# A change to a kernel

A Trainium2 kernel in Tile for eight cores. Each change is traced through the code before it is run; then its result is given, and at the end why.

## The inputs

From the reference program:

~~~python
D_MODEL = 2048
BATCH = 1
SEQ = 256
DEPTH = 2
N_META = 16
EPS = 1e-6
ATT_HEADS = 8
QK_NOPE = 128
QK_ROPE = 64
V_DIM = 128
Q_LORA = 512
KV_LORA = 256
ROPE_THETA = 10000.0
Q_BLOCK = 128
ATT_WIDTH = ATT_HEADS * V_DIM
SSM_GROUP = 16
SSM_WIDTH = D_MODEL - ATT_WIDTH
SSM_GROUPS = SSM_WIDTH // SSM_GROUP
SSM_STATE = 64
DT_MIN = 1e-3
DT_MAX = 1e-1
MIX_WIDTH = ATT_WIDTH + SSM_WIDTH
IN_COLS = Q_LORA + KV_LORA + QK_ROPE + SSM_WIDTH
D_FF = 5632
N_EXPERTS = 8
TOP_K = 2
D_FF_EXPERT = 1408
N_DENSE = (DEPTH + 1) // 2
N_MOE = DEPTH // 2
kernel_name = "hybrid_mla_s5_moe_encoder"
F32 = jnp.float32
~~~

The reference program's inputs, by name, type and shape, before any split over the cores:

~~~text
x: bfloat16 [1, 256, 2048]
meta_tokens: bfloat16 [16, 2048]
mix_norm: bfloat16 [2, 2048]
w_in: bfloat16 [2, 2048, 1856]
q_norm: bfloat16 [2, 512]
w_uq: bfloat16 [2, 512, 1536]
kv_norm: bfloat16 [2, 256]
w_ukv: bfloat16 [2, 256, 2048]
ssm_lambda_re: bfloat16 [2, 2, 64, 64]
ssm_lambda_im: bfloat16 [2, 2, 64, 64]
ssm_log_step: bfloat16 [2, 2, 64]
ssm_b_re: bfloat16 [2, 2, 64, 64, 16]
ssm_b_im: bfloat16 [2, 2, 64, 64, 16]
ssm_c_re: bfloat16 [2, 2, 64, 16, 64]
ssm_c_im: bfloat16 [2, 2, 64, 16, 64]
ssm_d: bfloat16 [2, 1024]
ssm_w_glu: bfloat16 [2, 1024, 1024]
attn_out_norm: bfloat16 [2, 1024]
ssm_out_norm: bfloat16 [2, 1024]
w_out: bfloat16 [2, 2048, 2048]
ffn_norm: bfloat16 [2, 2048]
dense_w_gate: bfloat16 [1, 2048, 5632]
dense_w_up: bfloat16 [1, 2048, 5632]
dense_w_down: bfloat16 [1, 5632, 2048]
moe_router: bfloat16 [1, 2048, 8]
moe_w_gate: bfloat16 [1, 8, 2048, 1408]
moe_w_up: bfloat16 [1, 8, 2048, 1408]
moe_w_down: bfloat16 [1, 8, 1408, 2048]
final_norm: bfloat16 [2048]
~~~

## The kernel

This version passes the check below. Parts that the changes do not touch are left out, as marked.

~~~python
import math
import numpy as np
from concourse import mybir
import concourse.bass as bass
F16 = mybir.dt.float16
BF = mybir.dt.bfloat16
F32 = mybir.dt.float32
U16 = mybir.dt.uint16
ALU = mybir.AluOpType
AF = mybir.ActivationFunctionType
AX = mybir.AxisListType
L = 272
META = 16
EPS = 1e-6
G8 = [list(range(8))]
R1, R2, R3, S, P = 0, 45056, 90112, 114688, 136960
MAGIC = 12582912.0
TWO_PI = 6.283185
def input_shard_spec():
    c8 = ("core_a", "core_b", "hbm")
    return {
        "w_uq": (None, None, c8),
# ... lines 23 to 43 left out
def _rope_consts():
    inv = 10000.0 ** (-np.arange(0, 64, 2, dtype=np.float64) / 64)
    ang = inv[:, None] * np.arange(L, dtype=np.float64)[None, :]
    c, s = np.cos(ang), np.sin(ang)
    cs = np.concatenate([c, c, s, s], 0)
    cd = np.concatenate([c, c, c, c], 0)
    sd = np.concatenate([s, s, s, s], 0)
    return cs, cd, sd
def kernel(tc, ins, outs):
    nc = tc.nc
    out = outs[0]
    V, A, PE, GP, SP = nc.vector, nc.scalar, nc.tensor, nc.gpsimd, nc.sync
# ... lines 56 to 62 left out
    NT = np.stack([nE, nE, nF, nF]).reshape(1, -1).repeat(128, 0)
    NM = np.stack([nE, nF]).reshape(1, -1).repeat(128, 0)
# ... lines 65 to 70 left out
    c4 = np.concatenate([(kk_[:, None] < kk_[None, :]).astype(np.float16), np.ones((128, 128), np.float16), np.tile(kk_[None, :].astype(np.float16), (128, 1))], 1)
# ... lines 72 to 75 left out
    rows = np.arange(832)
# ... lines 77 to 85 left out
        for dup in range(2):
            sel[40 + j, dup * 64 + j] = 1
    for j in range(32):
        for dup in range(2):
# ... lines 90 to 92 left out
    with tc.manual_schedule(engines={mybir.EngineType.SP, mybir.EngineType.PE, mybir.EngineType.DVE, mybir.EngineType.Activation, mybir.EngineType.Pool}), tc.sbuf_pool(name="main", bufs=1) as pool, tc.psum_pool(name="ps", bufs=8) as pp:
        cnt = [0]
        def T(off, shape, dt, name):
            cnt[0] += 1
            return pool.tile(list(shape), dt, offset=off, name=f"{name}_{cnt[0]}", tag=f"{name}_{cnt[0]}")
        def PS():
            cnt[0] += 1
            return pp.tile([128, 512], F32, name="ps", tag="ps")
        def mm(o, l, r, st, sp):
            PE.matmul(o, lhsT=l, rhs=r, start=st, stop=sp)
        def warm(n):
            if not n:
                return
            wps = PS()
            for _ in range(n):
                mm(wps[:, :], I16[:], I16[:].unsqueeze(1).to_broadcast([128, 4, 128]), True, True)
        def xchg(dst, src, repeat=None, rearrange=None):
            with tc.collective(replica_groups=G8, shared_outs=[dst], sems=1) as cc:
                (recv,) = cc.sems
                inc = cc.remote_dma_broadcast_einops(dst.bitcast(U16), src.bitcast(U16), remote_sem=recv, repeat=repeat, rearrange=rearrange)
                cc.wait_inc(recv, inc, acquire=[dst])
        gdump = nc.dram_tensor("gdump", [16, 4], F16, kind="Internal")
        gcnt = [0]
        def gate(t):
            g = gcnt[0]
            gcnt[0] += 1
            SP.dma_start(out=gdump[g:g + 1, 0:2], in_=t)
        pof = [P + 57184]
        def small(shape, dt, name):
            n = int(np.prod(shape[1:])) * (4 if dt == F32 else 2)
            t = T(pof[0], shape, dt, name)
            pof[0] += (n + 31) // 32 * 32
            assert pof[0] <= 196608 - 512
            return t
# ... lines 127 to 129 left out
        lamt = T(R3 + 14336, [32, 2, 2, 64], BF, "lamt")
        ldt = small([128, 32], BF, "ldt")
        gm0 = small([128, 16], F32, "gm0")
        gb = T(R3 + 23680, [16, 128], BF, "gb")
        XS = R2 + 28672
# ... lines 135 to 138 left out
        SP.dma_start(out=xt[2][0:16, :], in_=ins["x"][0, 240:256, :])
        xq = T(R3 + 23040, [128, 256], BF, "xq")
        SP.dma_start(out=xq[:], in_=ins["x"][0, 240:256, :].rearrange("t (c f) -> (t c) f", c=8))
        A.dma_start(out=C2[:], in_=d_c2[:, :])
        A.dma_start(out=gb[:], in_=ins["mix_norm"][0].rearrange("(k p) -> k p", p=128))
        for i, nm in enumerate(("ssm_lambda_re", "ssm_lambda_im")):
            for dup in range(2):
                A.dma_start(out=lamt[:, i, dup, :], in_=ins[nm].rearrange("l d g p -> (l d g) p"))
        A.dma_start(out=ldt[:], in_=ins["ssm_log_step"].rearrange("l d g -> (l d g)").unsqueeze(0).to_broadcast([128, 32]))
        PH = C2[:, 0:4]
        NT4 = C2[:, 4:68].rearrange("p (tj d) -> p tj d", d=2)
        NM2 = C2[:, 68:100].rearrange("p (tj d) -> p tj d", d=2)
        RJ = C2[:, 100:135]
        SGN = C2[:, 135:136]
        HPI = C2[:, 136:137]
        MHALF = C2[:, 137:145]
        ident = C1[:, 0:128]
        CS = C1[:, 128:400]
        C3 = T(P + 1600, [128, 544], F32, "c3")
        COSD, SIND = C3[:, 0:272], C3[:, 272:544]
# ... lines 159 to 162 left out
        IBF = T(P + 4544, [128, 128], BF, "ibf")
        V.tensor_copy(IBF[:], ident)
        V.tensor_copy(I16[:], ident)
        H = T(P + 4800, [128, 2, L], F32, "h")
        smw = {}
        def load_win(l, part):
            w = smw.setdefault(l, {})
            if part == 0:
                w["win"] = T(S, [128, 16, 232], BF, "win")
            wi = ins["w_in"][l].rearrange("(k p) f -> p k f", p=128)
            for h in range(2):
                ks = slice(8 * h, 8 * h + 8)
                if part == 0:
                    SP.dma_start(out=w["win"][:, ks, 0:104], in_=wi[:, ks, bass.ds(pid * 104, 104)])
                else:
                    SP.dma_start(out=w["win"][:, ks, 104:232], in_=wi[:, ks, bass.ds(pid * 128 + 832, 128)])
# ... lines 179 to 191 left out
        def load_glu(l):
            w = smw[l]
            w["wglu"] = T(S + 15616, [128, 8, 128], BF, "wglu")
            SP.dma_start(out=w["wglu"][:], in_=ins["ssm_w_glu"][l].rearrange("(k p) f -> p k f", p=128))
            w["wout"] = T(S + 7424, [128, 16, 256], BF, "wout")
            for h in range(4):
                SP.dma_start(out=w["wout"][:, 4 * h:4 * h + 4, :], in_=ins["w_out"][l, 512 * h:512 * h + 512].rearrange("(k p) f -> p k f", p=128))
        rawt = [None] * 4
        def load_raw(i):
            nm = ("ssm_b_re", "ssm_b_im", "ssm_c_re", "ssm_c_im")[i]
            off = P + 36832 + 4096 * i if i < 2 else R3 + 14848 + 4096 * (i - 2)
            if i < 2:
                t = T(off, [32, 2, 1024], BF, "raw")
                for dup in range(2):
                    SP.dma_start(out=t[:, dup, :], in_=ins[nm].rearrange("l d g a b -> (l d g) (a b)"))
            else:
                t = T(off, [32, 16, 2, 64], BF, "raw")
                for dup in range(2):
                    SP.dma_start(out=t[:, :, dup, :], in_=ins[nm].rearrange("l d g a b -> (l d g) a b"))
            rawt[i] = t
        gsc = nc.dram_tensor("gsc", [2, 832], BF, kind="Internal")
# ... lines 213 to 224 left out
        def load_w0(k0, k1):
            for k in range(k0, k1):
                ksl = slice(128 * k, 128 * k + 128)
                SP.dma_start(out=W0[k // 8][:, k % 8, 0:704], in_=ins["dense_w_gate"][0, ksl, :])
                SP.dma_start(out=W0[k // 8][:, k % 8, 768:1408], in_=ins["dense_w_up"][0, ksl, 0:640])
        def load_w0_tail():
            for h in range(2):
                SP.dma_start(out=W0[h][:, :, 704:768], in_=ins["dense_w_up"][0, 1024 * h:1024 * h + 1024, 640:704].rearrange("(k p) f -> p k f", p=128))
# ... lines 233 to 236 left out
        mkb = small([128, 2], BF, "mkb")
        dtT = small([16, 2, 8], BF, "dtT")
        def load_prm():
            for l in range(2):
                SP.dma_start(out=prm_b[0:104, l, 0:1], in_=gsc[l, bass.ds(pid * 104, 104)].unsqueeze(1))
        def load_prm2():
            for l in range(2):
                SP.dma_start(out=prm_b[:, l, 1:2], in_=ins["attn_out_norm"][l].unsqueeze(1))
                SP.dma_start(out=prm_b[:, l, 2:3], in_=ins["ssm_out_norm"][l].unsqueeze(1))
                SP.dma_start(out=prm_b[:, l, 3:5], in_=ins["ffn_norm"][l].rearrange("(k p) -> p k", p=128))
                SP.dma_start(out=prm_b[:, l, 5:7], in_=ins["mix_norm"][l, bass.ds(pid * 256, 256)].rearrange("(k p) -> p k", p=128))
                SP.dma_start(out=dtT[:, l, :], in_=ins["ssm_d"][l].rearrange("(g c) -> c g", c=16))
# ... lines 249 to 262 left out
        def load_rest0():
            SP.dma_start(out=xo[0][0:16, :], in_=ins["meta_tokens"][:, bass.ds(pid * 256, 256)])
            SP.dma_start(out=xo[0][16:128, :], in_=ins["x"][0, 0:112, bass.ds(pid * 256, 256)])
            SP.dma_start(out=xo[1][:, :], in_=ins["x"][0, 112:240, bass.ds(pid * 256, 256)])
            SP.dma_start(out=xo[2][0:16, :], in_=ins["x"][0, 240:256, bass.ds(pid * 256, 256)])
            load_glu(0)
            SP.dma_start(out=wr[:], in_=ins["moe_router"][0, bass.ds(pid * 256, 256), :].rearrange("(k p) e -> p k e", p=128))
            SP.dma_start(out=e8[:], in_=d_e8[bass.ds(pid * 128, 128), :])
            load_prm2()
            load_w0(4, 16)
            load_w0_tail()
        lamT = small([128, 2, 32], F32, "lamT")
        RAW = T(R2 + 24576, [128, 4, 16, 32], F16, "RAW")
        dtv = small([128, 32], F32, "dtv")
        def ssm_lam():
            ps = PS()
            for i in range(2):
                mm(ps[:, 32 * i:32 * i + 32], lamt[:, i].rearrange("r a b -> r (a b)"), IBF[0:32, 0:32], True, True)
            mm(ps[:, 64:80], gb[:], IBF[0:16, 0:16], True, True)
            V.tensor_copy(lamT[:].rearrange("p a b -> p (a b)"), ps[:, 0:64])
            V.tensor_copy(gm0[:], ps[:, 64:80])
            A.activation(out=dtv[:], in_=ldt[:], func=AF.Exp)
        def ssm_raw(i):
            ps = PS()
            for c in range(16):
                if i < 2:
                    src = rawt[i][:].rearrange("r u (p c) -> r c (u p)", c=16)[:, c, :]
                else:
                    src = rawt[i][:, c].rearrange("r u p -> r (u p)")
                mm(ps[:, 32 * c:32 * c + 32], src, IBF[0:32, 0:32], True, True)
            A.copy(RAW[:, i].rearrange("p c r -> p (c r)"), ps[:])
        def build_ssm(l, B0, B):
            sl = slice(16 * l, 16 * l + 16)
            n = [0]
            def sm():
                n[0] += 64
                assert n[0] <= 1536
                return T(B0 + n[0] - 64, [128, 16], F32, "bs")
            def tt(o, a, b, op):
                V.tensor_tensor(out=o, in0=a, in1=b, op=op)
            def fl2(t):
                return t.rearrange("p a b -> p (a b)")
            ZA = B0 + 1536
# ... lines 306 to 310 left out
            def nfrac(o, a, t):
                V.tensor_scalar(out=t, in0=a, scalar1=MAGIC, scalar2=None, op0=ALU.add)
                V.scalar_tensor_tensor(out=o, in0=t, scalar=MAGIC, in1=a, op0=ALU.subtract, op1=ALU.subtract)
# ... lines 314 to 343 left out
            COS = T(P + 15776, [128, 16, 35], F32, "COS")
            SIN = T(P + 18016, [128, 16, 35], F32, "SIN")
            D0 = T(P + 20256, [128, 16, 35], F32, "D0")
            rcy = COS
            RE = GP if l else V
# ... lines 349 to 364 left out
            SE = GP
            def st(o, a, b, op):
                SE.tensor_tensor(out=o, in0=a, in1=b, op=op)
# ... lines 368 to 393 left out
            def pterm(o, ta, xa):
                tt(o, tT[:, ta].unsqueeze(2).to_broadcast(sh), xa.unsqueeze(1).to_broadcast(sh), ALU.mult)
            EG = T(ZA, [128, 8, 16, 16], F16, "EG")
            tmpb = T(ZA + 4096, [128, 8, 16, 16], F16, "tmpb")
            ET = T(P + 22496, [128, 16, 128], F16, "ET")
            Fm = T(P + 26592, [128, 8, 16, 16], F16, "Fm")
            F2 = T(P + 30688, [128, 128, 16], F16, "F2")
            M = T(P + 34784, [128, 8, 128], F16, "M")
# ... lines 402 to 426 left out
            KC = T(ZA, [128, 8, 240], F16, "KC")
# ... lines 428 to 448 left out
            for s in range(8 if l else 0):
                SP.dma_start(out=M[16 * s:16 * s + 16, :, :], in_=KC[0:16, :, (7 - s) * 16:(7 - s) * 16 + 128])
            yield
            for q in range(4):
                ps = PS()
                mm(ps[0:64, :], I16[:, 64:128], Fl[:, 512 * q:512 * q + 512], True, True)
                mm(ps[64:128, :], I16[:, 0:64], Fl[:, 512 * q:512 * q + 512], True, True)
                A.copy(F2l[:, 512 * q:512 * q + 512], ps[:])
            if l == 0:
                for q in range(4):
                    ps = PS()
                    for s in range(8):
                        mm(ps[:, 0:256].rearrange("p (j c) -> p j c", j=2), Z16[:, 112 - 16 * s:240 - 16 * s], KC[:, 2 * q:2 * q + 2, (7 - s) * 16:(7 - s) * 16 + 128], s == 0, s == 7)
                    A.copy(fl2(M[:, 2 * q:2 * q + 2]), ps[:, 0:256])
            B.update(F=Ff, F2=F2)
            yield
        def rs_tok(ms_src, n, name):
            r = T(misc(n * 4), [128, n], F32, name)
            V.tensor_scalar(out=r[:], in0=ms_src, scalar1=EPS, scalar2=None, op0=ALU.add)
            GP.tensor_tensor(out=r[:], in0=r[:], in1=MHALF[:, 0:n], op=ALU.pow)
            return r
        mof = [0]
        def misc(nbytes):
            nb = (nbytes + 31) // 32 * 32
            if mof[0] + nb > 1024:
                mof[0] = 0
            o = P + 50688 + mof[0]
            mof[0] += nb
            return o
        def rows_of(dst, cols, tts, doff, scale=None):
            diag = T(doff, [128, len(tts), 128], F32, "diag")
            V.tensor_tensor(out=diag[:], in0=ident.unsqueeze(1).to_broadcast([128, len(tts), 128]), in1=cols.unsqueeze(2).to_broadcast([128, len(tts), 128]), op=ALU.mult)
            ps = PS()
            w = tts[-1][1] - tts[0][0]
            for j, (a, b) in enumerate(tts):
                a0 = a - tts[0][0]
                mm(ps[:, a0:a0 + b - a], ones[0:b - a, :], diag[0:b - a, j, 0:b - a], True, True)
            A.copy(dst, ps[:, 0:w])
            return ps
        def part_ss(sqs, col, tts, base):
            ps = PS()
            for j, (a, b) in enumerate(tts):
                for i, s in enumerate(sqs):
                    mm(ps[0:b - a, j:j + 1], s[:, a - base:b - base], col, i == 0, i == len(sqs) - 1)
            return ps
        T0 = [(0, 128), (128, 256), (256, 272)]
        T1 = [(16, 144), (144, 272)]
        warm(8)
        ssm_lam()
        warm(4)
        B = {}
        bgen = build_ssm(0, R3, B)
        next(bgen)
        XT = T(P + 6976, [128, 16, L], BF, "xt0")
        win0 = smw[0]["win"]
        wg32 = T(R2 + 12288, [128, 16, 104], F32, "wg32")
        whi = T(R2 + 5312, [128, 16, 104], F16, "whi")
        wlo = T(R2 + 8640, [128, 16, 104], F16, "wlo")
        wu0 = T(R2 + 40960, [128, 16, 128], F16, "wu0")
        def xtr(k0, k1):
            for k in range(k0, k1):
                ps = PS()
                for j, (a, b) in enumerate(T0):
                    mm(ps[:, a:b], xt[j][0:b - a, 128 * k:128 * k + 128], IBF[0:b - a, 0:b - a], True, True)
                if k % 2 == 0:
                    V.tensor_copy(XT[:, k, :], ps[:, 0:L])
                else:
                    A.copy(XT[:, k, :], ps[:, 0:L])
# ... lines 517 to 521 left out
        def ssq(j):
            a, b = T0[j]
            if j == 2:
                A.activation(out=junk[:, 0:256], in_=xq[:], func=AF.Square, scale=2048.0 ** -0.5, accum_out=sq8[:])
                return
            A.activation(out=junk[0:b - a, :], in_=xt[j][0:b - a, :], func=AF.Square, scale=2048.0 ** -0.5, accum_out=ss0[0:b - a, j:j + 1])
        def wfold(h):
            ks = slice(8 * h, 8 * h + 8)
            gbc = lambda n: gm0[:, ks].unsqueeze(2).to_broadcast([128, 8, n])
            GP.tensor_tensor(out=wg32[:, ks], in0=win0[:, ks, 0:104], in1=gbc(104), op=ALU.mult)
            A.copy(whi[:, ks], wg32[:, ks])
        def ufold(h):
            ks = slice(8 * h, 8 * h + 8)
            gbc = lambda n: gm0[:, ks].unsqueeze(2).to_broadcast([128, 8, n])
            GP.tensor_tensor(out=wu0[:, ks], in0=win0[:, ks, 104:232], in1=gbc(128), op=ALU.mult)
        def wfold2(h):
            ks = slice(8 * h, 8 * h + 8)
            V.tensor_tensor(out=wlo[:, ks], in0=wg32[:, ks], in1=whi[:, ks], op=ALU.subtract)
        ssq(0)
        ssq(1)
        ssq(2)
        V.tensor_reduce(out=sel8[:], in_=ident.rearrange("p (t c) -> p t c", c=8), axis=AX.X, op=ALU.add)
        xtr(0, 16)
        mC0 = T(P + 51712, [128, 2 * L + 12], F16, "mC")
        GP.memset(mC0[:], 0.0)
        wfold(0)
        wfold(1)
        ps = PS()
        mm(ps[0:16, 0:1], sel8[:], sq8[:], True, True)
        V.tensor_copy(ss0[0:16, 2:3], ps[0:16, 0:1])
        rh0t = rs_tok(ss0[:], 3, "rh0")
        wfold2(0)
        wfold2(1)
        ufold(0)
        ufold(1)
        def prep0():
            V.tensor_copy(mkb[0:104, :], mkf[0:104, :])
            V.tensor_copy(prm[:, :, 0:1], prm_b[:, :, 0:1])
        def own_h():
            for m in range(2):
                ps = PS()
                for j, (a, b) in enumerate(T0):
                    mm(ps[:, a:b], xo[j][0:b - a, 128 * m:128 * m + 128], IBF[0:b - a, 0:b - a], True, True)
                A.copy(H[:, m, :], ps[:, 0:L])
        def send_A(l, gcol, q0, tts, hsq):
            w = L - q0
            n3 = len(tts)
            mA = T(P + 56064, [128, 2 * w + 2 * n3], F16, "mA")
            if n3 == 3:
                GP.memset(mA[:, 2 * w:], 0.0)
            for g in range(2):
                V.tensor_scalar(out=mA[:, g * w:(g + 1) * w], in0=H[:, g, q0:L], scalar1=prm[:, l, gcol + g:gcol + g + 1], scalar2=None, op0=ALU.mult)
            A.activation(out=hsq[:], in_=H[:, :, q0:L], func=AF.Square)
            ps = part_ss([hsq[:, 0], hsq[:, 1]], onec[:, 0:1], tts, q0)
            mv = mA[:, 2 * w:].bitcast(F32)
            for j, (a, b) in enumerate(tts):
                V.tensor_copy(mv[0:b - a, j:j + 1], ps[0:b - a, j:j + 1])
            XG = T(P + 6976, [128, 8, 2 * w + 2 * n3], F16, "XG")
            xchg(XG[:], mA[:], repeat="R p f -> S p R f")
            warm(10)
            ms = T(misc(12), [128, n3], F32, "msA")
            V.tensor_reduce(out=ms[:], in_=XG[:, :, 2 * w:].bitcast(F32).rearrange("p r c -> p c r"), axis=AX.X, op=ALU.add)
            r = rs_tok(ms[:], n3, "rA")
            return XG, r
        def mixer(l, get_x, rh, B, TA, W, loads, hooks):
            hk = lambda nm: hooks.get(nm, lambda: None)()
            q0 = 0 if l == 0 else META
            nq = L - q0
            tq = T0 if l == 0 else T1
            n3 = len(tq)
            XO = P + 6976
            nh = 1 if l else 2
            CW = nh * L
            psc, psu = PS(), PS()
            cws = [lambda k: W["win"][:, k, 0:104]] if l else [lambda k: whi[:, k, :], lambda k: wlo[:, k, :]]
            uw = (lambda k: W["win"][:, k, 104:232]) if l else (lambda k: wu0[:, k, :])
            Rh = T(TA + 14752, [128, L], F32, "Rh") if l else T(TA + 22272, [128, L], F32, "Rh")
            for k in range(16):
                mm(psc[0:104, 0:L], cws[0](k), get_x(k), k == 0, l == 1 and k == 15)
            rows_of(Rh[:], rh(), T0, TA + 19104)
            hk("rows")
            for cw in cws[1:]:
                for k in range(16):
                    mm(psc[0:104, 0:L], cw(k), get_x(k), False, k == 15)
            for k in range(8):
                mm(psu[:, 0:L], uw(k), get_x(k), k == 0, False)
            if l:
                mC = T(P + 51712, [128, CW + 12], F16, "mC")
                GP.memset(mC[:], 0.0)
            else:
                mC = mC0
            c32 = T(TA + 13120, [128, L], F32, "c32")
            V.tensor_tensor(out=c32[0:104, :], in0=psc[0:104, 0:L], in1=Rh[0:104, :], op=ALU.mult)
            sq = T(TA + 14208, [128, L], BF, "sqc")
            A.activation(out=sq[0:104, :], in_=c32[0:104, :], func=AF.Square)
            if l:
                V.tensor_scalar(out=mC[0:104, 0:L], in0=c32[0:104, :], scalar1=prm[0:104, l, 0:1], scalar2=None, op0=ALU.mult)
            else:
                cg = T(TA + 20640, [128, L], F32, "cg")
                V.tensor_scalar(out=cg[0:104, :], in0=c32[0:104, :], scalar1=prm[0:104, l, 0:1], scalar2=None, op0=ALU.mult)
                V.tensor_copy(mC[0:104, 0:L], cg[0:104, :])
                V.tensor_tensor(out=mC[0:104, L:2 * L], in0=cg[0:104, :], in1=mC[0:104, 0:L], op=ALU.subtract)
            ps = PS()
            for j, (a, b) in enumerate(T0):
                mm(ps[0:b - a, j:j + 1], sq[0:104, a:b], mkb[0:104, 1:2], True, True)
            for j, (a, b) in enumerate(tq):
                mm(ps[0:b - a, 3 + j:4 + j], sq[0:104, a:b], mkb[0:104, 0:1], True, True)
            mv = mC[:, CW:].bitcast(F32)
            V.tensor_copy(mv[:, 0:2], ps[:, 0:2])
            V.tensor_copy(mv[:, 3:5], ps[:, 3:5])
            V.tensor_copy(mv[0:16, 2:3], ps[0:16, 2:3])
            if len(tq) == 3:
                V.tensor_copy(mv[0:16, 5:6], ps[0:16, 5:6])
            CG = T(P + 36832, [128, 8, L + 12], F16, "CG") if l else T(R2 + 28672, [128, 8, CW + 12], F16, "CG")
            xchg(CG[:], mC[:], repeat="R p f -> S p R f")
            loads(0, CG[0:1, 0, 0:2])
            for k in range(8, 16):
                mm(psu[:, 0:L], uw(k), get_x(k), False, k == 15)
            hk("postC")
            def ssm():
                u16 = T(TA, [128, L], F16, "u16")
                V.tensor_tensor(out=u16[:], in0=psu[:, 0:L], in1=Rh[:], op=ALU.mult)
                ut = T(TA + 544, [34, 8, 8, 16], F16, "ut")
# ... lines 645 to 654 left out
                U = T(TA + 2592, [128, 8, 34], F16, "U")
# ... lines 656 to 704 left out
                y = psy[:, q0:L]
                w1 = T(TA + 3136, [128, nq], F32, "w1")
                w2 = T(TA + 4224, [128, nq], F32, "w2")
                g2 = T(TA + 12032, [128, nq], F32, "g2")
                A.activation(out=w1[:], in_=y, func=AF.Square)
                V.tensor_scalar(out=w1[:], in0=w1[:], scalar1=0.044715, scalar2=1.0, op0=ALU.mult, op1=ALU.add)
                V.tensor_tensor(out=w1[:], in0=w1[:], in1=y, op=ALU.mult)
                A.activation(out=w2[:], in_=w1[:], func=AF.Tanh, scale=math.sqrt(2.0 / math.pi))
                V.scalar_tensor_tensor(out=g2[:], in0=w2[:], scalar=1.0, in1=y, op0=ALU.add, op1=ALU.mult)
                mG = T(P + 52288, [128, nq], F16, "mG")
                A.activation(out=mG[:], in_=g2[:], func=AF.Copy, scale=0.5)
                GG = T(P + 41376, [128, 8, nq], F16, "GG")
                xchg(GG[:], mG[:], repeat="R p f -> S p R f")
                loads(1, GG[0:1, 0, 0:2])
                yield (g2, GG)
            def att():
                V.tensor_scalar(out=W["wq"][:, :, 192:224], in0=W["wq"][:, :, 160:192], scalar1=-1.0, scalar2=None, op0=ALU.mult)
# ... lines 722 to 769 left out
                PT = T(XO + 6752, [128, 3, nq], F16, "PT")
# ... lines 771 to 792 left out
                for i, (ka, kb) in enumerate(T0):
                    if i == 1:
                        V.tensor_copy(PT[0:kb - ka, i, :], pst[i][0:kb - ka, 0:nq])
                    else:
                        A.copy(PT[0:kb - ka, i, :], pst[i][0:kb - ka, 0:nq])
                pso = PS()
                for i, (ka, kb) in enumerate(T0):
                    mm(pso[:, 0:nq], Vv[0:kb - ka, i, :], PT[0:kb - ka, i, :], i == 0, i == 2)
                mO = T(P + 53408, [128, nq + 2 * n3], F16, "mO")
                GP.memset(mO[:, nq:], 0.0)
                sq2 = T(TA + 21728, [128, nq], BF, "sq2")
                A.activation(out=sq2[:], in_=pso[:, 0:nq], func=AF.Square)
                V.tensor_scalar(out=mO[:, 0:nq], in0=pso[:, 0:nq], scalar1=prm[:, l, 1:2], scalar2=None, op0=ALU.mult)
                ps = part_ss([sq2[:]], onec[:, 1:2], tq, q0)
                mv = mO[:, nq:].bitcast(F32)
                for j, (a, b) in enumerate(tq):
                    V.tensor_copy(mv[0:b - a, j:j + 1], ps[0:b - a, j:j + 1])
                OG = T(P + 36832, [128, 8, nq + 2 * n3], F16, "OG")
                xchg(OG[:], mO[:], repeat="R p f -> S p R f")
                yield OG
            gs, ga = ssm(), att()
            next(gs)
            hk("postU")
            next(ga)
            hk("att0")
            next(ga)
            hk("att0b")
            next(ga)
            next(gs)
            next(ga)
            next(ga)
            hk("att1")
            g2, GG = next(gs)
            next(ga)
            OG = next(ga)
            def glu():
                psg = PS()
                for k in range(8):
                    mm(psg[:, 0:nq], W["wglu"][:, k, :], GG[:, k, :], k == 0, k == 7)
                th = T(TA + 22272, [128, nq], F32, "th")
                A.activation(out=th[:], in_=psg[:, 0:nq], func=AF.Tanh, scale=0.5)
                V.scalar_tensor_tensor(out=g2[:], in0=th[:], scalar=1.0, in1=g2[:], op0=ALU.add, op1=ALU.mult)
                mS = T(P + 52832, [128, nq + 2 * n3], F16, "mS")
                GP.memset(mS[:, nq:], 0.0)
                sq3 = T(TA + 14208, [128, nq], BF, "sq3")
                A.activation(out=sq3[:], in_=g2[:], func=AF.Square, scale=0.25)
                V.tensor_scalar(out=mS[:, 0:nq], in0=g2[:], scalar1=prm[:, l, 2:3], scalar2=0.25, op0=ALU.mult, op1=ALU.mult)
                ps = part_ss([sq3[:]], onec[:, 1:2], tq, q0)
                mv = mS[:, nq:].bitcast(F32)
                for j, (a, b) in enumerate(tq):
                    V.tensor_copy(mv[0:b - a, j:j + 1], ps[0:b - a, j:j + 1])
                SG = T(P + 45728, [128, 8, nq + 2 * n3], F16, "SG")
                xchg(SG[:], mS[:], repeat="R p f -> S p R f")
                warm(6)
                return SG
            SG = glu()
            def omm(pw, buf, kb0, m):
                for k in range(8):
                    mm(pw[m][:, 0:nq], W["wout"][:, kb0 + k, 128 * m:128 * m + 128], buf[:, k, 0:nq], k == 0, k == 7)
            def orow(buf, ro):
                ms = T(misc(12), [128, n3], F32, "ms")
                V.tensor_reduce(out=ms[:], in_=buf[:, :, nq:].bitcast(F32).rearrange("p r c -> p c r"), axis=AX.X, op=ALU.add)
                r = rs_tok(ms[:], n3, "rs")
                R = T(ro, [128, nq], F32, "R")
                rows_of(R[:], r[:], tq, TA + 19104)
                return R
            def oadd(pw, R, m):
                t = T(TA + 3136 + 1088 * m, [128, nq], F32, "wo")
                V.tensor_tensor(out=t[:], in0=pw[m][:, 0:nq], in1=R[:], op=ALU.mult)
                V.tensor_tensor(out=H[:, m, q0:L], in0=H[:, m, q0:L], in1=t[:], op=ALU.add)
            po, pz = [PS(), PS()], [PS(), PS()]
            omm(po, OG, 0, 0)
            omm(po, OG, 0, 1)
            RO = orow(OG, TA + 16928)
            oadd(po, RO, 0)
            oadd(po, RO, 1)
            omm(pz, SG, 8, 0)
            omm(pz, SG, 8, 1)
            RS = orow(SG, TA + 18016)
            oadd(pz, RS, 0)
            oadd(pz, RS, 1)
        def glu_hid(pg, pu, R, R05, n, hid_out, i, base, rows=128):
            a = T(base, [128, n], F32, "ga")
            b = T(base + 1088, [128, n], F32, "gb")
            t = T(base + 2176 + 1088 * (i % 2), [128, n], F32, "gt")
            V.tensor_tensor(out=a[0:rows], in0=pg, in1=R[0:rows], op=ALU.mult)
            V.tensor_tensor(out=b[0:rows], in0=pu, in1=R05[0:rows], op=ALU.mult)
            A.activation(out=t[0:rows], in_=a[0:rows], func=AF.Tanh, scale=0.5)
            V.scalar_tensor_tensor(out=t[0:rows], in0=t[0:rows], scalar=1.0, in1=a[0:rows], op0=ALU.add, op1=ALU.mult)
            V.tensor_tensor(out=hid_out, in0=t[0:rows], in1=b[0:rows], op=ALU.mult)
        def loads0(step, t):
            if step == 0:
                gate(t)
                load_rest0()
        def rows0():
            prep0()
            next(bgen)
        def postC0():
            next(bgen)
            next(bgen)
        def postU0():
            for i in range(4):
                ssm_raw(i)
        def nx():
            next(bgen)
        def nx2():
            next(bgen)
            next(bgen)
            warm(6)
            next(bgen)
        def att1():
            for _ in bgen:
                pass
            A.activation(out=sq8[:], in_=sq8[:], func=AF.Exp)
            V.tensor_copy(prm[:, :, 1:8], prm_b[:, :, 1:8])
            own_h()
        mixer(0, lambda k: XT[:, k, :], lambda: rh0t[:], B, R2, smw[0], loads0, {"rows": rows0, "postC": postC0, "postU": postU0, "att0": nx2, "att0b": nx, "att1": att1})
        hsq = T(R2 + 23360, [128, 2, L], BF, "hsq")
        XG, rA = send_A(0, 3, 0, T0, hsq)
        gate(XG[0:1, 0, 0:2])
        DD = T(R3, [128, 6, 2048], BF, "DD")
# ... lines 914 to 922 left out
        MG = [T(R2 + 22528 * i, [128, 8, 1408], BF, "MG") for i in range(2)]
        MU = [T(R1 + 22528 * i, [128, 8, 1408], BF, "MU") for i in range(2)]
        def load_moe(t, nm, k0, k1):
            for k in range(k0, k1):
                SP.dma_start(out=t[k // 8][:, k % 8, :], in_=ins[nm][0, 0, 128 * k:128 * k + 128, :])
        B1 = {}
        bgen = build_ssm(1, R2 + 28672, B1)
        RF = T(P + 49024, [128, L], F32, "RF")
        rows_of(RF[:], rA[:], T0, R2 + 19104)
        load_moe(MG, "moe_w_gate", 0, 8)
        hid = T(P + 45728, [128, 6, L], F16, "hid0")
        GP.memset(hid[64:128, 5, :], 0.0)
        next(bgen)
        next(bgen)
        wsel = lambda k: (W0[k // 8], k % 8)
        xk = lambda k: XG[:, k // 2, (k % 2) * L:(k % 2 + 1) * L]
        for f in range(5):
            pg, pu = PS(), PS()
            for o, w in ((pg, 0), (pu, 768)):
                for k in range(16):
                    t, kk = wsel(k)
                    mm(o[:, 0:L], t[:, kk, w + 128 * f:w + 128 * f + 128], xk(k), k == 0, k == 15)
            glu_hid(pg[:, 0:L], pu[:, 0:L], RF, RF, L, hid[:, f, :], f, P + 51712)
            next(bgen)
            if f == 1:
                next(bgen)
        pg = PS()
        for k in range(16):
# ... lines 951 to 972 left out
                mm(ps[:, 0:L], I16[:], dst[m][:, r, :], r == 0, r == 7)
            V.tensor_tensor(out=H[:, m, :], in0=H[:, m, :], in1=ps[:, 0:L], op=ALU.add)
        NQ = 256
        hsq = T(R3 + 23360, [128, 2, L], BF, "hsq")
        XG1, rA1 = send_A(1, 5, 0, T0, hsq)
        gate(XG1[0:1, 0, 0:2])
        load_moe(MG, "moe_w_gate", 12, 16)
        def loads1(step, t):
            gate(t)
            if step == 0:
                load_moe(MU, "moe_w_up", 0, 16)
# ... lines 984 to 989 left out
        V.tensor_tensor(out=wrg[:], in0=wr[:], in1=prm[:, 1, 3:5].unsqueeze(2).to_broadcast([128, 2, 8]), op=ALU.mult)
# ... lines 991 to 993 left out
        hsq = T(R3 + 23360, [128, 2, NQ], BF, "hsq")
        A.activation(out=hsq[:], in_=H[:, :, META:L], func=AF.Square)
# ... lines 996 to 1019 left out
        def Q(shape, dt, name):
            n = int(np.prod(shape[1:])) * (2 if dt in (F16, BF) else 4)
            t = T(qo[0], shape, dt, name)
            qo[0] += (n + 31) // 32 * 32
            assert qo[0] <= P + 28640
            return t
        lgm = Q([128, 2, 9], F32, "lgm")
        V.tensor_reduce(out=lgm[:].rearrange("p j c -> p (j c)"), in_=XT2[:, :, 512:548].bitcast(F32).rearrange("p r c -> p c r"), axis=AX.X, op=ALU.add)
        rr = rs_tok(lgm[:, :, 8], 2, "rr")
        lg = Q([128, 2, 8], F32, "lg")
        V.tensor_tensor(out=lg[:], in0=lgm[:, :, 0:8], in1=rr[:].unsqueeze(2).to_broadcast([128, 2, 8]), op=ALU.mult)
# ... lines 1031 to 1034 left out
        V.tensor_tensor(out=lo8[:], in0=lg[:], in1=e8[:].unsqueeze(1).to_broadcast([128, 2, 8]), op=ALU.mult)
        lo = Q([128, 2], F32, "lo")
        V.tensor_reduce(out=lo[:], in_=lo8[:], axis=AX.X, op=ALU.add)
        mask = Q([128, 2], F32, "mask")
        V.tensor_tensor(out=mask[:], in0=lo[:], in1=m8[:, :, 1], op=ALU.is_ge)
# ... lines 1040 to 1048 left out
        V.tensor_tensor(out=mr[:], in0=mask[:], in1=rr[:], op=ALU.mult)
        pos = Q([128, 4], F32, "pos")
        V.tensor_copy(pos[:, 0:3], psp[:, 0:3])
        ST = T(P + 19872, [128, 2, 128], F16, "ST")
        SG_ = T(P + 20896, [128, 2, 128], F16, "SGt")
        S2 = T(P + 20384, [128, 2, 128], F16, "S2")
        XA = T(P + 45728, [128, 16, 128], F16, "XA")
        hid = T(P + 24576, [128, 11, 128], F16, "hid1")
        Y = T(P + 15776, [128, 2048], F16, "Y")
# ... lines 1058 to 1064 left out
        V.tensor_tensor(out=ga[:, :, 0], in0=m8[:, :, 1], in1=m8[:, :, 0], op=ALU.subtract)
        V.tensor_tensor(out=ga[:, :, 1], in0=lo[:], in1=m8[:, :, 0], op=ALU.subtract)
        A.activation(out=ga[:], in_=ga[:], func=AF.Exp)
        go = Q([128, 2], F32, "go")
        V.tensor_scalar(out=go[:], in0=ga[:, :, 0], scalar1=2.0, scalar2=2.0, op0=ALU.mult, op1=ALU.add)
        V.reciprocal(out=go[:], in_=go[:])
        V.tensor_tensor(out=go[:], in0=go[:], in1=ga[:, :, 1], op=ALU.mult)
        V.tensor_tensor(out=go[:], in0=go[:], in1=mask[:], op=ALU.mult)
        def moe_gather():
            for q in range(4):
                ps = PS()
                for i in range(4):
                    k = 4 * q + i
                    for j in range(2):
                        mm(ps[:, 128 * i:128 * i + 128], XT2[:, k // 2, 256 * j + 128 * (k % 2):256 * j + 128 * (k % 2) + 128], ST[:, j, :], j == 0, j == 1)
                o = XA[:, 4 * q:4 * q + 4, :].rearrange("p a b -> p (a b)")
                if q % 2 == 0:
                    V.tensor_copy(o, ps[:])
                else:
                    A.copy(o, ps[:])
        def moe_s2():
            for j in range(2):
                V.tensor_scalar(out=SG_[:, j, :], in0=IOTA, scalar1=pos[:, j:j + 1], scalar2=go[:, j:j + 1], op0=ALU.is_equal, op1=ALU.mult)
            ps = PS()
            for j in range(2):
                mm(ps[:, 128 * j:128 * j + 128], SG_[:, j, :], I16[:], True, True)
            A.copy(S2[:].rearrange("p j t -> p (j t)"), ps[:, 0:256])
# ... lines 1092 to 1144 left out
        V.tensor_tensor(out=hf[:], in0=pf[:].rearrange("p (m t) -> p m t", m=16), in1=gf[:].unsqueeze(2).to_broadcast([128, 16, 32]), op=ALU.mult)
        sqf = T(P + 17984, [128, 16, 32], BF, "sqf")
        A.activation(out=sqf[:].rearrange("p m t -> p (m t)"), in_=pf[:], func=AF.Square)
# ... lines 1148 to 1151 left out
        pso = PS()
# ... lines 1153 to 1159 left out
        V.tensor_scalar(out=mF[:], in0=pso[:], scalar1=rf[:, 0:1], scalar2=None, op0=ALU.mult)
        FG = T(P + 6976, [128, 8, 512], BF, "FG")
# ... lines 1162 to 1166 left out
~~~

## The check

Each version is built for the chip and then run in the instruction-level simulator with its race detector on. The run must end, and the outputs must be finite and agree with the reference within bounds. A version can fail by a data race, a semaphore race, a deadlock, NaN or inf, wrong values, a read of memory that it has not written, or a refusal by the build. The simulator fills memory that was never written with NaN and refuses most reads of bytes that still belong to an earlier tile. Tile gives a tile its slot at its first write; tiles of one tag take their slots in the order in which the code first writes them, while other ready work may be reordered; a deadlock over slots is found when the kernel is built. The race detector takes semaphore waits and drains, with what follows from them, as order. Queue order serves between TensorE's matmuls and transposes, except in the row-tile case below; on another engine it does not order a compute instruction's write after an earlier compute instruction's read, whatever the distance. It also counts as data races, when nothing orders them, two engines on one PSUM bank and 32-partition quadrant, reads included; two matmuls from different row tiles of one tiling mode into one bank and quadrant; and two Pool instructions in which different Q7 cores both read or both write the same 16 partitions, the cores being counted from each operand's start partition. A wait on an engine's compute instruction covers its earlier compute instructions. Most reads of SBUF or PSUM bytes last written under another tensor's name are refused, padding included.

## Change 1, to the kernel above

~~~diff
--- before.py
+++ after.py
@@ -139,12 +139,11 @@
         SP.dma_start(out=xt[2][0:16, :], in_=ins["x"][0, 240:256, :])
         xq = T(R3 + 23040, [128, 256], BF, "xq")
         SP.dma_start(out=xq[:], in_=ins["x"][0, 240:256, :].rearrange("t (c f) -> (t c) f", c=8))
+        for i, nm in enumerate(("ssm_lambda_re", "ssm_lambda_im")):
+            A.dma_start(out=lamt[:, i, 0, :], in_=ins[nm].rearrange("l d g p -> (l d g) p"))
+        A.dma_start(out=ldt[:], in_=ins["ssm_log_step"].rearrange("l d g -> (l d g)").unsqueeze(0).to_broadcast([128, 32]))
         A.dma_start(out=C2[:], in_=d_c2[:, :])
         A.dma_start(out=gb[:], in_=ins["mix_norm"][0].rearrange("(k p) -> k p", p=128))
-        for i, nm in enumerate(("ssm_lambda_re", "ssm_lambda_im")):
-            for dup in range(2):
-                A.dma_start(out=lamt[:, i, dup, :], in_=ins[nm].rearrange("l d g p -> (l d g) p"))
-        A.dma_start(out=ldt[:], in_=ins["ssm_log_step"].rearrange("l d g -> (l d g)").unsqueeze(0).to_broadcast([128, 32]))
         PH = C2[:, 0:4]
         NT4 = C2[:, 4:68].rearrange("p (tj d) -> p tj d", d=2)
         NM2 = C2[:, 68:100].rearrange("p (tj d) -> p tj d", d=2)
@@ -276,11 +275,10 @@
         dtv = small([128, 32], F32, "dtv")
         def ssm_lam():
             ps = PS()
+            V.tensor_copy(lamt[:, :, 1, :], lamt[:, :, 0, :])
             for i in range(2):
                 mm(ps[:, 32 * i:32 * i + 32], lamt[:, i].rearrange("r a b -> r (a b)"), IBF[0:32, 0:32], True, True)
-            mm(ps[:, 64:80], gb[:], IBF[0:16, 0:16], True, True)
             V.tensor_copy(lamT[:].rearrange("p a b -> p (a b)"), ps[:, 0:64])
-            V.tensor_copy(gm0[:], ps[:, 64:80])
             A.activation(out=dtv[:], in_=ldt[:], func=AF.Exp)
         def ssm_raw(i):
             ps = PS()
@@ -454,6 +452,7 @@
                 mm(ps[0:64, :], I16[:, 64:128], Fl[:, 512 * q:512 * q + 512], True, True)
                 mm(ps[64:128, :], I16[:, 0:64], Fl[:, 512 * q:512 * q + 512], True, True)
                 A.copy(F2l[:, 512 * q:512 * q + 512], ps[:])
+            yield
             if l == 0:
                 for q in range(4):
                     ps = PS()
@@ -489,13 +488,13 @@
             ps = PS()
             for j, (a, b) in enumerate(tts):
                 for i, s in enumerate(sqs):
-                    mm(ps[0:b - a, j:j + 1], s[:, a - base:b - base], col, i == 0, i == len(sqs) - 1)
+                    mm(ps[:, j:j + 1], s[:, a - base:a - base + 128], col, i == 0, i == len(sqs) - 1)
             return ps
         T0 = [(0, 128), (128, 256), (256, 272)]
         T1 = [(16, 144), (144, 272)]
         warm(8)
         ssm_lam()
-        warm(4)
+        warm(5)
         B = {}
         bgen = build_ssm(0, R3, B)
         next(bgen)
@@ -541,6 +540,9 @@
         ssq(1)
         ssq(2)
         V.tensor_reduce(out=sel8[:], in_=ident.rearrange("p (t c) -> p t c", c=8), axis=AX.X, op=ALU.add)
+        ps = PS()
+        mm(ps[:, 0:16], gb[:], IBF[0:16, 0:16], True, True)
+        V.tensor_copy(gm0[:], ps[:, 0:16])
         xtr(0, 16)
         mC0 = T(P + 51712, [128, 2 * L + 12], F16, "mC")
         GP.memset(mC0[:], 0.0)
@@ -549,6 +551,7 @@
         ps = PS()
         mm(ps[0:16, 0:1], sel8[:], sq8[:], True, True)
         V.tensor_copy(ss0[0:16, 2:3], ps[0:16, 0:1])
+        warm(4)
         rh0t = rs_tok(ss0[:], 3, "rh0")
         wfold2(0)
         wfold2(1)
@@ -568,14 +571,13 @@
             n3 = len(tts)
             mA = T(P + 56064, [128, 2 * w + 2 * n3], F16, "mA")
             if n3 == 3:
-                GP.memset(mA[:, 2 * w:], 0.0)
+                GP.memset(hsq[:, :, L:384], 0.0)
             for g in range(2):
                 V.tensor_scalar(out=mA[:, g * w:(g + 1) * w], in0=H[:, g, q0:L], scalar1=prm[:, l, gcol + g:gcol + g + 1], scalar2=None, op0=ALU.mult)
-            A.activation(out=hsq[:], in_=H[:, :, q0:L], func=AF.Square)
+            A.activation(out=hsq[:, :, 0:w], in_=H[:, :, q0:L], func=AF.Square)
             ps = part_ss([hsq[:, 0], hsq[:, 1]], onec[:, 0:1], tts, q0)
             mv = mA[:, 2 * w:].bitcast(F32)
-            for j, (a, b) in enumerate(tts):
-                V.tensor_copy(mv[0:b - a, j:j + 1], ps[0:b - a, j:j + 1])
+            V.tensor_copy(mv, ps[:, 0:n3])
             XG = T(P + 6976, [128, 8, 2 * w + 2 * n3], F16, "XG")
             xchg(XG[:], mA[:], repeat="R p f -> S p R f")
             warm(10)
@@ -595,7 +597,7 @@
             psc, psu = PS(), PS()
             cws = [lambda k: W["win"][:, k, 0:104]] if l else [lambda k: whi[:, k, :], lambda k: wlo[:, k, :]]
             uw = (lambda k: W["win"][:, k, 104:232]) if l else (lambda k: wu0[:, k, :])
-            Rh = T(TA + 14752, [128, L], F32, "Rh") if l else T(TA + 22272, [128, L], F32, "Rh")
+            Rh = T(TA + 22272, [128, L], F32, "Rh")
             for k in range(16):
                 mm(psc[0:104, 0:L], cws[0](k), get_x(k), k == 0, l == 1 and k == 15)
             rows_of(Rh[:], rh(), T0, TA + 19104)
@@ -605,6 +607,8 @@
                     mm(psc[0:104, 0:L], cw(k), get_x(k), False, k == 15)
             for k in range(8):
                 mm(psu[:, 0:L], uw(k), get_x(k), k == 0, False)
+            sq = T(TA + 14208, [128, 384], BF, "sqc")
+            GP.memset(sq[:, L:], 0.0)
             if l:
                 mC = T(P + 51712, [128, CW + 12], F16, "mC")
                 GP.memset(mC[:], 0.0)
@@ -612,8 +616,7 @@
                 mC = mC0
             c32 = T(TA + 13120, [128, L], F32, "c32")
             V.tensor_tensor(out=c32[0:104, :], in0=psc[0:104, 0:L], in1=Rh[0:104, :], op=ALU.mult)
-            sq = T(TA + 14208, [128, L], BF, "sqc")
-            A.activation(out=sq[0:104, :], in_=c32[0:104, :], func=AF.Square)
+            A.activation(out=sq[0:104, 0:L], in_=c32[0:104, :], func=AF.Square)
             if l:
                 V.tensor_scalar(out=mC[0:104, 0:L], in0=c32[0:104, :], scalar1=prm[0:104, l, 0:1], scalar2=None, op0=ALU.mult)
             else:
@@ -623,15 +626,11 @@
                 V.tensor_tensor(out=mC[0:104, L:2 * L], in0=cg[0:104, :], in1=mC[0:104, 0:L], op=ALU.subtract)
             ps = PS()
             for j, (a, b) in enumerate(T0):
-                mm(ps[0:b - a, j:j + 1], sq[0:104, a:b], mkb[0:104, 1:2], True, True)
+                mm(ps[:, j:j + 1], sq[0:104, a:a + 128], mkb[0:104, 1:2], True, True)
             for j, (a, b) in enumerate(tq):
-                mm(ps[0:b - a, 3 + j:4 + j], sq[0:104, a:b], mkb[0:104, 0:1], True, True)
+                mm(ps[:, 3 + j:4 + j], sq[0:104, a:a + 128], mkb[0:104, 0:1], True, True)
             mv = mC[:, CW:].bitcast(F32)
-            V.tensor_copy(mv[:, 0:2], ps[:, 0:2])
-            V.tensor_copy(mv[:, 3:5], ps[:, 3:5])
-            V.tensor_copy(mv[0:16, 2:3], ps[0:16, 2:3])
-            if len(tq) == 3:
-                V.tensor_copy(mv[0:16, 5:6], ps[0:16, 5:6])
+            V.tensor_copy(mv[:, 0:3 + n3], ps[:, 0:3 + n3])
             CG = T(P + 36832, [128, 8, L + 12], F16, "CG") if l else T(R2 + 28672, [128, 8, CW + 12], F16, "CG")
             xchg(CG[:], mC[:], repeat="R p f -> S p R f")
             loads(0, CG[0:1, 0, 0:2])
@@ -710,9 +709,9 @@
                 V.tensor_scalar(out=w1[:], in0=w1[:], scalar1=0.044715, scalar2=1.0, op0=ALU.mult, op1=ALU.add)
                 V.tensor_tensor(out=w1[:], in0=w1[:], in1=y, op=ALU.mult)
                 A.activation(out=w2[:], in_=w1[:], func=AF.Tanh, scale=math.sqrt(2.0 / math.pi))
+                mG = T(P + 52288, [128, nq], F16, "mG")
+                V.scalar_tensor_tensor(out=mG[:], in0=w2[:], scalar=1.0, in1=y, op0=ALU.add, op1=ALU.mult)
                 V.scalar_tensor_tensor(out=g2[:], in0=w2[:], scalar=1.0, in1=y, op0=ALU.add, op1=ALU.mult)
-                mG = T(P + 52288, [128, nq], F16, "mG")
-                A.activation(out=mG[:], in_=g2[:], func=AF.Copy, scale=0.5)
                 GG = T(P + 41376, [128, 8, nq], F16, "GG")
                 xchg(GG[:], mG[:], repeat="R p f -> S p R f")
                 loads(1, GG[0:1, 0, 0:2])
@@ -799,14 +798,14 @@
                 for i, (ka, kb) in enumerate(T0):
                     mm(pso[:, 0:nq], Vv[0:kb - ka, i, :], PT[0:kb - ka, i, :], i == 0, i == 2)
                 mO = T(P + 53408, [128, nq + 2 * n3], F16, "mO")
-                GP.memset(mO[:, nq:], 0.0)
-                sq2 = T(TA + 21728, [128, nq], BF, "sq2")
-                A.activation(out=sq2[:], in_=pso[:, 0:nq], func=AF.Square)
+                sq2 = T(TA + 21728, [128, 384], BF, "sq2")
+                if n3 == 3:
+                    GP.memset(sq2[:, nq:], 0.0)
+                A.activation(out=sq2[:, 0:nq], in_=pso[:, 0:nq], func=AF.Square)
                 V.tensor_scalar(out=mO[:, 0:nq], in0=pso[:, 0:nq], scalar1=prm[:, l, 1:2], scalar2=None, op0=ALU.mult)
                 ps = part_ss([sq2[:]], onec[:, 1:2], tq, q0)
                 mv = mO[:, nq:].bitcast(F32)
-                for j, (a, b) in enumerate(tq):
-                    V.tensor_copy(mv[0:b - a, j:j + 1], ps[0:b - a, j:j + 1])
+                V.tensor_copy(mv, ps[:, 0:n3])
                 OG = T(P + 36832, [128, 8, nq + 2 * n3], F16, "OG")
                 xchg(OG[:], mO[:], repeat="R p f -> S p R f")
                 yield OG
@@ -819,7 +818,9 @@
             hk("att0b")
             next(ga)
             next(gs)
+            hk("rot")
             next(ga)
+            hk("att1b")
             next(ga)
             hk("att1")
             g2, GG = next(gs)
@@ -830,45 +831,48 @@
                 for k in range(8):
                     mm(psg[:, 0:nq], W["wglu"][:, k, :], GG[:, k, :], k == 0, k == 7)
                 th = T(TA + 22272, [128, nq], F32, "th")
-                A.activation(out=th[:], in_=psg[:, 0:nq], func=AF.Tanh, scale=0.5)
+                A.activation(out=th[:], in_=psg[:, 0:nq], func=AF.Tanh, scale=0.25)
                 V.scalar_tensor_tensor(out=g2[:], in0=th[:], scalar=1.0, in1=g2[:], op0=ALU.add, op1=ALU.mult)
                 mS = T(P + 52832, [128, nq + 2 * n3], F16, "mS")
-                GP.memset(mS[:, nq:], 0.0)
-                sq3 = T(TA + 14208, [128, nq], BF, "sq3")
-                A.activation(out=sq3[:], in_=g2[:], func=AF.Square, scale=0.25)
+                sq3 = T(TA + 14208, [128, 384], BF, "sq3")
+                if n3 == 3:
+                    GP.memset(sq3[:, nq:], 0.0)
+                A.activation(out=sq3[:, 0:nq], in_=g2[:], func=AF.Square, scale=0.25)
                 V.tensor_scalar(out=mS[:, 0:nq], in0=g2[:], scalar1=prm[:, l, 2:3], scalar2=0.25, op0=ALU.mult, op1=ALU.mult)
                 ps = part_ss([sq3[:]], onec[:, 1:2], tq, q0)
                 mv = mS[:, nq:].bitcast(F32)
-                for j, (a, b) in enumerate(tq):
-                    V.tensor_copy(mv[0:b - a, j:j + 1], ps[0:b - a, j:j + 1])
+                V.tensor_copy(mv, ps[:, 0:n3])
                 SG = T(P + 45728, [128, 8, nq + 2 * n3], F16, "SG")
                 xchg(SG[:], mS[:], repeat="R p f -> S p R f")
-                warm(6)
                 return SG
             SG = glu()
             def omm(pw, buf, kb0, m):
                 for k in range(8):
                     mm(pw[m][:, 0:nq], W["wout"][:, kb0 + k, 128 * m:128 * m + 128], buf[:, k, 0:nq], k == 0, k == 7)
-            def orow(buf, ro):
-                ms = T(misc(12), [128, n3], F32, "ms")
-                V.tensor_reduce(out=ms[:], in_=buf[:, :, nq:].bitcast(F32).rearrange("p r c -> p c r"), axis=AX.X, op=ALU.add)
-                r = rs_tok(ms[:], n3, "rs")
-                R = T(ro, [128, nq], F32, "R")
-                rows_of(R[:], r[:], tq, TA + 19104)
-                return R
             def oadd(pw, R, m):
                 t = T(TA + 3136 + 1088 * m, [128, nq], F32, "wo")
                 V.tensor_tensor(out=t[:], in0=pw[m][:, 0:nq], in1=R[:], op=ALU.mult)
                 V.tensor_tensor(out=H[:, m, q0:L], in0=H[:, m, q0:L], in1=t[:], op=ALU.add)
             po, pz = [PS(), PS()], [PS(), PS()]
+            def orow_r(buf):
+                ms = T(misc(12), [128, n3], F32, "ms")
+                V.tensor_reduce(out=ms[:], in_=buf[:, :, nq:].bitcast(F32).rearrange("p r c -> p c r"), axis=AX.X, op=ALU.add)
+                return rs_tok(ms[:], n3, "rs")
+            def orow_R(r, ro):
+                R = T(ro, [128, nq], F32, "R")
+                rows_of(R[:], r[:], tq, TA + 19104)
+                return R
+            rO = orow_r(OG)
             omm(po, OG, 0, 0)
             omm(po, OG, 0, 1)
-            RO = orow(OG, TA + 16928)
+            RO = orow_R(rO, TA + 16928)
+            warm(3)
             oadd(po, RO, 0)
-            oadd(po, RO, 1)
+            rS = orow_r(SG)
             omm(pz, SG, 8, 0)
             omm(pz, SG, 8, 1)
-            RS = orow(SG, TA + 18016)
+            oadd(po, RO, 1)
+            RS = orow_R(rS, TA + 18016)
             oadd(pz, RS, 0)
             oadd(pz, RS, 1)
         def glu_hid(pg, pu, R, R05, n, hid_out, i, base, rows=128):
@@ -895,6 +899,9 @@
                 ssm_raw(i)
         def nx():
             next(bgen)
+        def nxx():
+            next(bgen)
+            next(bgen)
         def nx2():
             next(bgen)
             next(bgen)
@@ -906,8 +913,8 @@
             A.activation(out=sq8[:], in_=sq8[:], func=AF.Exp)
             V.tensor_copy(prm[:, :, 1:8], prm_b[:, :, 1:8])
             own_h()
-        mixer(0, lambda k: XT[:, k, :], lambda: rh0t[:], B, R2, smw[0], loads0, {"rows": rows0, "postC": postC0, "postU": postU0, "att0": nx2, "att0b": nx, "att1": att1})
-        hsq = T(R2 + 23360, [128, 2, L], BF, "hsq")
+        mixer(0, lambda k: XT[:, k, :], lambda: rh0t[:], B, R2, smw[0], loads0, {"rows": rows0, "postC": postC0, "postU": postU0, "att0": nx2, "att0b": nx, "rot": nxx, "att1b": nx, "att1": att1})
+        hsq = T(R2 + 5312, [128, 2, 384], BF, "hsq")
         XG, rA = send_A(0, 3, 0, T0, hsq)
         gate(XG[0:1, 0, 0:2])
         DD = T(R3, [128, 6, 2048], BF, "DD")
@@ -928,7 +935,6 @@
         B1 = {}
         bgen = build_ssm(1, R2 + 28672, B1)
         RF = T(P + 49024, [128, L], F32, "RF")
-        rows_of(RF[:], rA[:], T0, R2 + 19104)
         load_moe(MG, "moe_w_gate", 0, 8)
         hid = T(P + 45728, [128, 6, L], F16, "hid0")
         GP.memset(hid[64:128, 5, :], 0.0)
@@ -942,6 +948,8 @@
                 for k in range(16):
                     t, kk = wsel(k)
                     mm(o[:, 0:L], t[:, kk, w + 128 * f:w + 128 * f + 128], xk(k), k == 0, k == 15)
+                if f == 0 and w == 0:
+                    rows_of(RF[:], rA[:], T0, R2 + 19104)
             glu_hid(pg[:, 0:L], pu[:, 0:L], RF, RF, L, hid[:, f, :], f, P + 51712)
             next(bgen)
             if f == 1:
@@ -973,7 +981,7 @@
                 mm(ps[:, 0:L], I16[:], dst[m][:, r, :], r == 0, r == 7)
             V.tensor_tensor(out=H[:, m, :], in0=H[:, m, :], in1=ps[:, 0:L], op=ALU.add)
         NQ = 256
-        hsq = T(R3 + 23360, [128, 2, L], BF, "hsq")
+        hsq = T(R3 + 5312, [128, 2, 384], BF, "hsq")
         XG1, rA1 = send_A(1, 5, 0, T0, hsq)
         gate(XG1[0:1, 0, 0:2])
         load_moe(MG, "moe_w_gate", 12, 16)
~~~

### Trace

1. The diff in order:
 - The A-queue loads are reordered, and `lamt` gets only dup 0 by DMA.
 - `ssm_lam`: V copies dup 0 to dup 1; the `gb` matmul and `gm0` copy move to after `ssq(2)`.
 - `build_ssm`: one more `yield`. `part_ss`: full 128-row outputs.
 - Warm counts change.
 - `send_A`: `hsq` is padded to 384 columns and sits at R2/R3 + 5312; one `mv` copy.
 - `mixer`: `Rh` is at TA+22272 for both layers; `sq`, `sq2`, `sq3` are 384 wide; single `mv` copies.
 - `mG` is written unhalved by V, and the tanh scale becomes 0.25.
 - New hooks `rot` and `att1b`; `orow` is split and its parts reordered.
 - Layer 0 FFN: `rows_of(RF[:], ...)` moves from before `load_moe(MG, "moe_w_gate", 0, 8)` into the f = 0 loop.

2. Does the copy `lamt[:, :, 1, :] <- lamt[:, :, 0, :]` read filled bytes? Both i values of dup 0 come from the A DMAs. The copy covers [32, 2, 64] in disjoint halves, and both matmuls follow it. The tile spans R3+14336 to 14848, so its size is unchanged. Filled and legal.

3. Is `gb` intact at its later matmul? It lies at R3+23680..23936. The only build step in between is the first `next(bgen)`. Printed scratch of `build_ssm` on base R3, over all its steps, reaches ZA+8192 = R3+9728; the rest of that step is left out. `gm0` is written by V before `wfold(0)` reads it, and its output is [128, 16] from K = 16. Nothing printed breaks it.

4. `part_ss` with T0 and base 0 reads columns 0:128, 128:256 and 256:384. `send_A` zeroes 272:384 of both halves of `hsq`, and the activation writes 0:272. With T1 and base 16 the slices are 0:128 and 128:256, so the unfilled tail in layer 1 is never read. `sq2` and `sq3` follow the same rule with nq = 272 or 256. Every output row is written, so `V.tensor_copy(mv, ps[:, 0:n3])` reads only written PSUM and fills all of `mA`, `mO` and `mS`, whose memsets are gone. The extra rows of the third column are sums of zeros. Values and coverage hold.

5. Mixer statistics: `sq[0:104, a:a + 128]` for T0 ends at 384, zeroed by Pool from column 272. For layer 1, T1 gives 16:144 and 144:272. The copy takes `0:3 + n3`, that is 6 or 5 columns; in layer 1 the sixth stays zero from the memset of `mC`. This closes by counting.

6. Offsets:
 - `sq` ends at TA+14208+768 = 14976. It would meet the old layer-1 `Rh` at 14752, but `Rh` is now at 22272..23360.
 - `sq2` runs from 21728 to 22496 and overlaps `Rh` (22272). The last printed read of `Rh` is `u16` at the start of `ssm()`, before `sq2`. `th` at 22272 follows `part_ss` through `psg`.
 - `hsq` takes 1536 bytes at R2+5312; the `wo` tiles end at R2+3136+2176 = 5312.
 These lifetimes do not cross in the printed lines.

7. Gating algebra: formerly g = 0.5·g2 was sent and tanh(0.5·Wg) taken. Now g2 is sent and tanh(0.25·W·g2) taken, which is the same number. The final factor 0.25 still applies to (1+th)·g2. `mG` reads `w2` in SBUF and `y` in PSUM, one PSUM tensor input, which the Trainium skill's PSUM page allows on VectorE. Equal.

8. Generator counts: layer 0 now takes 1+1+2+3+1+2+1 = 11 calls of `next` before `att1` drains the rest. Most yields are in left-out lines, so exhaustion cannot be checked. The same holds for the layer 1 total, whose later consumers are also left out. This stays open.

9. The split `orow`: `rO` is formed before `omm(po...)`, `RO` from `rO`, `rS` from `SG`, and `RS` from `rS`. The diag at TA+19104 is used twice in sequence. Live PSUM tiles are four accumulators plus short ones, under eight. No fault appears.

10. The moved `rows_of(RF[:], rA[:], T0, R2 + 19104)`. RF itself is still written before `glu_hid` of f = 0 reads it. The question is whether its scratch is free at the new place. `diag = T(doff, [128, len(tts), 128], F32, "diag")` needs 3·128·4 = 1536 bytes, R2+19104 to R2+20640. `MG = [T(R2 + 22528 * i, [128, 8, 1408], BF, "MG") ...]` gives MG[0] the range R2 to R2+22528. A row k takes 2816 bytes: k = 6 is 16896..19712 and k = 7 is 19712..22528. The scratch covers parts of both.

11. Order before the change: `rows_of` wrote and read its diag, then `load_moe(MG, "moe_w_gate", 0, 8)` loaded MG[0] over the dead scratch. Order now: the load writes k = 0..7 first (SP DMAs). Then f = 0, w = 0 runs its 16 matmuls, and only then does V write `diag` at R2+19104. MG[0] is not dead at that point: it is the MoE gate weight. Its consumer is in left-out `moe_ffn` lines, but the load of rows 12:16 after `send_A(1, ...)` shows that the tensor is still being assembled for layer 1. No printed line reloads rows 6 and 7.

12. Can the two tiles be sequenced? MG[0] takes its place at the first DMA. `diag` must wait for MG[0] to be released, and the release depends on all of MG[0]'s accessors, including the later MoE matmuls. Those need the layer 1 activations, which need H after the dense FFN, which needs `glu_hid` of f = 0, which reads RF, which `rows_of` produces from `diag`. So `diag` waits for MG[0], MG[0] for the MoE matmuls, and the MoE matmuls for `diag`. The cycle is closed. V is also held at the `diag` write, so nothing later on V can free it. An allocation of `diag` ahead of the earlier-written MG[0] would break the cycle, but the code writes MG[0] first. If the places were granted anyway, rows 6 and 7 of MG[0] would be read after being last written as `diag`, which the simulator refuses.

13. Weighing: steps 2 to 7 and 9 close; step 8 is open only through unseen lines. The overlap in steps 10 to 12 follows from printed offsets and order, and no schedule respecting that order escapes it. The forecast is that the build finds a deadlock over the bytes shared by `diag` and MG[0]. The second possibility is a refused read of MG[0].

Verdict before the run: it deadlocks (chance of passing: 5 in 100).

### Result

The version deadlocked.

~~~text
concourse.bass_interp.DeadlockException: Deadlock detected!
Tile x1_293_1437 (needed by I-1439, InstTensorTensor from kernel.py::365) is waiting for a slot of tag 'x1_293' (without tag= or offset=, a tile's tag is its name) of pool 'main' (bufs=1); live tiles on the bytes of that tag's free slots: mag_263_1291.
Tile diag_277_1341 (needed by I-1342, InstTensorTensor from kernel.py::479) is waiting for a slot of tag 'diag_277' (without tag= or offset=, a tile's tag is its name) of pool 'main' (bufs=1); live tiles on the bytes of that tag's free slots: MG_249_1258.
If tiles on the same bytes must be live at the same time, give one of them other bytes, for example with offset= or a larger ring window.
Core 0, ins I-1344, InstMatmult from kernel.py::102 deadlocked waiting for instruction I-1342, InstTensorTensor from kernel.py::479 to complete in instruction I-1344
Core 0, ins I-1345, InstMatmult from kernel.py::102 deadlocked waiting for instruction I-1342, InstTensorTensor from kernel.py::479 to complete in instruction I-1345
Core 0, ins I-1345, InstMatmult from kernel.py::102 deadlocked waiting for instruction I-1344, InstMatmult from kernel.py::102 to start in instruction I-1345
Core 0, ins I-1346, InstMatmult from kernel.py::102 deadlocked waiting for instruction I-1345, InstMatmult from kernel.py::102 to start in instruction I-1346
Core 0, ins I-1347, InstTensorCopy from kernel.py::485 deadlocked waiting for instruction I-1345, InstMatmult from kernel.py::102 to complete in instruction I-1347
Core 0, ins I-1347, InstTensorCopy from kernel.py::485 deadlocked waiting for instruction I-1344, InstMatmult from kernel.py::102 to complete in instruction I-1347
Core 0, ins I-1348, InstMatmult from kernel.py::102 deadlocked waiting for instruction
~~~

## Trying a fix

Steps 10 to 12 found it: diag_277 (I-1342, line 479) waits for MG_249. The line-102 matmuls and line-485 copy follow; x1_293 behind mag_263 is likely secondary. The load must follow the moved rows_of, which keeps the move and needs no other bytes.

~~~diff
--- before.py
+++ after.py
@@ -936,5 +936,4 @@
         bgen = build_ssm(1, R2 + 28672, B1)
         RF = T(P + 49024, [128, L], F32, "RF")
-        load_moe(MG, "moe_w_gate", 0, 8)
         hid = T(P + 45728, [128, 6, L], F16, "hid0")
         GP.memset(hid[64:128, 5, :], 0.0)
@@ -951,4 +950,5 @@
                 if f == 0 and w == 0:
                     rows_of(RF[:], rA[:], T0, R2 + 19104)
+                    load_moe(MG, "moe_w_gate", 0, 8)
             glu_hid(pg[:, 0:L], pu[:, 0:L], RF, RF, L, hid[:, f, :], f, P + 51712)
             next(bgen)
~~~

With diag first written before MG[0], the load waits only for the three row matmuls, which need nothing from MG[0]. Rows 0 to 7 are still loaded once, before the printed load of rows 12 to 16. SP now issues them after any DMA of two build steps, which need no MG data. The remaining risk is a fault hidden behind this one, such as the wider sq, sq2, sq3 or moved hsq meeting a tile in left-out lines. Chance of passing: 82 in 100.

The patched version passed the check.

The run confirms that first writing `diag` before `MG[0]` cures the fault; it was not run on a chip. The move of `rows_of` stays; the early start of loading rows 0 to 7 is given up. "waits only for the three row matmuls" is false: earlier tiles there, such as `hsq` at R2+5312, also hold the load. "The load must follow" is too strong: free bytes for `diag` would serve. The pass shows that `x1_293` needed no cure of its own; how its wait hung on `diag` lies in left-out lines.

## Why change 1 failed

The rule that decides is that a tile takes its slot at its first write, as the check's text states, and a tile still live on the same bytes holds it off. Before the change `diag` was written and read ahead of the load, so `MG[0]` took dead bytes and nothing that produced RF waited for it.

On a chip. The build stops while the instructions are being ordered, so no program exists and nothing reaches a chip.

The trace in hindsight. The forecast was right. Steps 10 to 12 decided it, and the range R2+19104 to R2+20640 inside `MG[0]` recounts correctly. Step 12's link through the MoE matmuls rested on left-out lines. Step 13's alternative, a refused read of `MG[0]`, did not occur, as the build stopped first. Step 8's open doubt about the `next` count is settled by the patched version, which keeps the same yields and hooks; its eleven calls recount. One piece of evidence in step 11 is weak: `t[k // 8]` puts rows 12:16 into `MG[1]`, so that load says nothing about `MG[0]`. That `MG[0]` was still live is shown by the message.

To carry over. When a call that makes a scratch tile at a fixed offset moves past a load, check which tile the load has first written on those bytes, and whether that tile's release depends on the scratch's own result.
